# A change to a kernel

A Trainium2 kernel in raw Bass. Each change is traced through the code before it is run; then its result is given, and at the end why.

## The inputs

From the reference program:

~~~python
D_MODEL = 1024
BATCH = 1
SEQ = 256
DEPTH = 2
N_MEM = 256
HEAD_DIM = 64
EPS = 1e-6
MASK_VALUE = -1e9
LB_FLOOR = 1e-30
FOX_W = D_MODEL // 4
FOX_H = FOX_W // HEAD_DIM
FOX_BLOCK = 128
HG_W = D_MODEL // 4
HG_H = HG_W // HEAD_DIM
HG_K = HEAD_DIM
HG_V = HEAD_DIM
HG_CHUNK = 64
M2_W = D_MODEL // 2
M2_P = HEAD_DIM
M2_H = M2_W // M2_P
M2_G = 2
M2_N = 128
M2_CONV = 4
M2_CHUNK = 128
M2_CONV_CH = M2_W + 2 * M2_G * M2_N
D_MIX = FOX_W + HG_W + M2_W
IN_SPLITS = (FOX_W, FOX_W, FOX_W, FOX_H, HG_W, HG_W, HG_W, HG_W, M2_W, M2_CONV_CH, M2_H)
D_IN = 3 * FOX_W + FOX_H + 4 * HG_W + M2_W + M2_CONV_CH + M2_H
XA_H = 4
XA_D = D_MODEL // XA_H
D_FF = 128 * ((8 * D_MODEL // 3 + 127) // 128)
N_EXPERTS = 8
TOP_K = 2
MOE_BLOCK = 128
N_DENSE = (DEPTH + 1) // 2
N_MOE = DEPTH // 2
kernel_name = 'hybrid_fox_hgrn2_ssd_moe_trunk'
~~~

The reference program's inputs, by name, type and shape:

~~~text
x: float32 [1, 256, 1024]
mem: float32 [1, 256, 1024]
mix_norm_w: float32 [2, 1024]
w_in: float32 [2, 1024, 3340]
fox_f_bias: float32 [2, 4]
fox_norm_w: float32 [2, 256]
hg_lb_raw: float32 [2, 256]
hg_norm_w: float32 [2, 256]
m2_conv_w: float32 [2, 4, 1024]
m2_conv_b: float32 [2, 1024]
m2_dt_bias: float32 [2, 8]
m2_a_log: float32 [2, 8]
m2_d: float32 [2, 8]
m2_norm_w: float32 [2, 512]
w_out: float32 [2, 1024, 1024]
xa_norm_w: float32 [2, 1024]
xa_mem_norm_w: float32 [2, 1024]
xa_w_q: float32 [2, 1024, 1024]
xa_w_kv: float32 [2, 1024, 2048]
xa_w_o: float32 [2, 1024, 1024]
ffn_norm_w: float32 [2, 1024]
ffn_w1: float32 [1, 1024, 5632]
ffn_w2: float32 [1, 2816, 1024]
moe_router: float32 [1, 1024, 8]
moe_w1: float32 [1, 8, 1024, 5632]
moe_w2: float32 [1, 8, 2816, 1024]
final_norm_w: float32 [1024]
~~~

## The kernel

This version passes the check below. Parts that the changes do not touch are left out, as marked.

~~~python
from contextlib import ExitStack
import numpy as np
import concourse.bass as bass
from concourse import mybir
ALU = mybir.AluOpType
ACT = mybir.ActivationFunctionType
F32 = mybir.dt.float32
F32R = mybir.dt.float32r
U32 = mybir.dt.uint32
AX = mybir.AxisListType
P = 128
D = 1024
S = 256
NT = S // P
KT = D // P
DEPTH = 2
DFF = 2816
NF = DFF // P
NE = 8
# ... lines 20 to 24 left out
LEVELS = (1, 2, 4, 8, 16, 32, 64)
CW = 2048
RING = 4
XRING = 6
HRING = 3
PASSES = 2
# ... lines 31 to 34 left out
FFN_CHUNKS = W1_CHUNKS + W2_CHUNKS
# ... lines 36 to 71 left out
    for half in LEVELS:
# ... lines 73 to 75 left out
def build(nc, x, mem, par, con, lvl, lin_w, ffn_w, out):
    groups = []
    for layer in range(DEPTH):
# ... lines 79 to 84 left out
    def evac_count(g):
        return sum(by_dve(q) == by_dve(g) for q in groups[:GI[g] + 1] if q[0] != "w1")
    def chunk0(layer, name=None):
        base = layer * (LIN_CHUNKS + FFN_CHUNKS)
        return base + (LIN_CHUNKS if name is None else 2 * PIDX[name])
    MOE0 = chunk0(1)
    with ExitStack() as ctx:
        def sb(name, shape, dt=F32):
            return ctx.enter_context(nc.sbuf_tensor(name, shape, dt))[:]
        def sem(name):
            return ctx.enter_context(nc.semaphore(name))
# ... lines 96 to 98 left out
        def over(name, at, n):
            return nc.alloc_sbuf_tensor_at(name, [P, n], F32R, offset=arena_at + 4 * at)[:]
# ... lines 101 to 103 left out
        whi = sb("whi", [P, HRING, CW], F32R)
        h = sb("h", [P, NT, D])
        xn = sb("xn", [P, NT, D])
        xTh, xTl = sb("xTh", [P, KT, S], F32R), sb("xTl", [P, KT, S], F32R)
        mTh, mTl = sb("mTh", [P, KT * S], F32R), sb("mTl", [P, KT * S], F32R)
        memTh, memTl = (m.rearrange("p (k s) -> p k s", k=KT) for m in (mTh, mTl))
        xgh, xgl = (m.rearrange("p (e k s) -> p e k s", e=2, k=KT) for m in (mTh, mTl))
# ... lines 111 to 123 left out
        def carve(at, *shape):
            n = int(np.prod(shape))
            assert at + n <= ARENA, at + n
            v = arena[:, at:at + n]
            if len(shape) == 1:
                return v
            names = "abcd"[:len(shape)]
            return v.rearrange(f"p ({' '.join(names)}) -> p {' '.join(names)}",
                               **{c: s for c, s in zip(names[1:], shape[1:])})
        def const(name):
            return consts[:, CCOL[name][0]:CCOL[name][1]]
        def par_(name, layer=None):
            a, b = PCOL[name if layer is None else (name, layer)]
            return params[:, a:b]
# ... lines 138 to 170 left out
        qX = carve(0, KT, S)
        Px = carve(2048, 4 * NT, S)
        PTx = carve(11264, 4, 2, S)
        hTh, hTl = (over(name, at, NF * S).rearrange("p (f s) -> p f s", f=NF)
# ... lines 175 to 187 stand in the diff
        raw12 = small_(NT * 12).rearrange("p (t c) -> p t c", c=12)
        X12, AX12, EX12, Z12, ZZ12, PO12, SP12, A12 = (
            small_(NT * 12).rearrange("p (t c) -> p t c", c=12) for _ in range(8))
# ... lines 191 to 201 left out
        lg = small_(NT * NE).rearrange("p (t e) -> p t e", e=NE)
        top8 = small_(NT * 8).rearrange("p (t e) -> p t e", e=8)
        idx8 = small_(NT * 8).rearrange("p (t e) -> p t e", e=8)
        idxf = small_(NT * 8).rearrange("p (t e) -> p t e", e=8)
        gd = small_(NT)
        ge = small_(NT)
        gs = small_(NT)
        g12 = small_(2 * NT).rearrange("p (k t) -> p k t", k=2)
        oh = small_(NT * NE).rearrange("p (t e) -> p t e", e=NE)
        routed = small_(NT * NE).rearrange("p (t e) -> p t e", e=NE)
        gates = small_(NT * (NE + 1)).rearrange("p (t e) -> p t e", e=NE + 1)
        pos = small_(PASSES * NT * (NE + 1)).rearrange("p (r t e) -> p r t e", r=PASSES, t=NT)
        most = small_(1)
        over_flag = small_(1)
        pb = ctx.enter_context(nc.psum_tensor("pb", [P, 8, 512], F32))[:]
        slot_loaded = [sem(f"slot_loaded{i}") for i in range(RING)]
        hi_ready = sem("hi_ready")
        lo_ready = sem("lo_ready")
        w_used = sem("w_used")
# ... lines 221 to 235 left out
        lin_dve = sem("lin_dve")
# ... lines 237 to 280 left out
        g_ready = sem("g_ready")
        hT_hi = sem("hT_hi")
# ... lines 283 to 288 stand in the diff
        x_loaded = [sem(f"x_loaded{i}") for i in range(XRING)]
        sel_ready = sem("sel_ready")
        gathered = sem("gathered")
        xg_hi = sem("xg_hi")
        xg_lo = sem("xg_lo")
# ... lines 294 to 300 left out
        rt_lg = sem("rt_lg")
        rt_d = sem("rt_d")
        rt_e = sem("rt_e")
        fin_ready = sem("fin_ready")
        def moe_chunk(p):
            return MOE0 + p * NE * FFN_CHUNKS
        def projected(eng, name, layer):
            eng.wait_ge(w_used, chunk0(layer, name) + 2)
# ... lines 309 to 314 left out
        def _(sp):
# ... lines 316 to 318 left out
            def load(n, src):
                if n >= RING:
                    sp.wait_ge(w_used, n - RING + 1)
# ... lines 322 to 330 left out
            sp.wait_ge(w_used, chunk0(1, "xo0") + 1)
            def load_experts(p):
                with sp.Fori(0, NE // 2) as pair:
                    for e in range(2):
                        for c in range(FFN_CHUNKS):
                            m = e * FFN_CHUNKS + c
                            sp.wait_ge(w_used, pair * (2 * FFN_CHUNKS) + (moe_chunk(p) + m - XRING + 1))
                            sp.dma_start(xraw_slots[m % XRING], ffn_w[1 + pair * 2 + e, c]
                                         ).then_inc(x_loaded[m % XRING], 16)
            load_experts(0)
            sp.wait_ge(routed_ok, 1)
# ... lines 342 to 345 left out
            sp.dma_start(out.rearrange("b (t p) d -> p (b t) d", p=P), xn[:, :, :]).then_inc(out_sent, 16)
# ... lines 347 to 360 left out
        def _(act):
            split, squares = [0], [0]
            def split_to(n):
                while split[0] <= min(n, MOE0 - 1):
                    m = split[0]
                    act.wait_ge(slot_loaded[m % RING], 16 * (m // RING + 1))
                    if m >= HRING:
                        act.wait_ge(w_used, m - HRING + 1)
                    nc.scalar.activation(whi[:, m % HRING, :], raw[:, m % RING, :], ACT.Copy).then_inc(hi_ready, 1)
# ... lines 370 to 372 left out
            def mean_square(src, by_dve=True):
# ... lines 374 to 376 left out
                nc.scalar.activation(sq[:, 1, :], src[:, 1, :], ACT.Square, scale=D ** -0.5,
                                     accum_out=ssq[:, 1:2]).then_inc(sq_act, 1)
            act.wait_ge(x_in, 16)
            mean_square(h, False)
            act.wait_ge(lbx_ready, 1)
# ... lines 382 to 387 stand in the diff
                    for i in range(2):
                        k = 2 * b + i
                        ins = nc.scalar.activation(dst[:, k, :], pb[:, 4 + b, i * S:(i + 1) * S], ACT.Copy,
                                                   scale=w[:, k:k + 1])
                    ins.then_inc(xT_hi, 1)
            def take(name, layer, *ops):
                after(name, layer)
                projected(act, name, layer)
                b = bank(name, layer)
                for dst, a, z, func, scale, one in ops:
# ... lines 398 to 403 stand in the diff
                return ap.rearrange("p (b a) s -> p b (a s)", b=2)
            for layer in range(DEPTH):
# ... lines 406 to 419 left out
                nc.scalar.activation(EX12, AX12, ACT.Exp, scale=-1.0).then_inc(e12_ready, 1)
                nc.scalar.activation(hr, cols(hfT), ACT.Exp, scale=-1.0).then_inc(hg_e, 1)
# ... lines 422 to 458 left out
                nc.scalar.activation(xs, pb[:, 6:8, :], ACT.Copy).then_inc(m2_xs, 1)
# ... lines 460 to 486 left out
                nc.scalar.activation(PTx[:, 0:2, :, :].rearrange("p h m s -> p h (m s)"), pb[:, 4:6, :],
                                     ACT.Copy).then_inc(xa_pta, 1)
                for i in range(2):
                    act.wait_ge(xa_o, 2 * layer + i + 1)
# ... lines 491 to 496 stand in the diff
                    for j in range(NF // 2):
                        split_to(chunk0(0) + 2 * j + 1 + HRING)
                        act.wait_ge(w_used, chunk0(0) + 2 * j + 2)
                        b = 2 * (j % 2)
                        nc.scalar.activation(silu[:, j % 2, :, :], pb[:, b:b + 2, 0:S], ACT.Silu).then_inc(silu_ready, 1)
                        act.wait_ge(g_ready, j + 1)
# ... lines 503 to 526 stand in the diff
                                         ACT.Copy).then_inc(y_hi, 1)
                def selection_turned(expert):
                    act.wait_ge(selT_psum, expert + 1)
                    nc.scalar.activation(selT, pb[:, 6, 0:S], ACT.Copy).then_inc(selT_ready, 1)
                def two_experts(pair, last):
                    for e in range(2):
                        expert = pair * 2 + (e + p * NE)
                        lag = pair * 2 + (e + p * (NE + 1))
                        done = [HRING]
                        def split_experts(m):
                            while done[0] <= m and not (last and e * FFN_CHUNKS + done[0] >= 2 * FFN_CHUNKS):
                                c = e * FFN_CHUNKS + done[0]
                                at = pair * (2 * FFN_CHUNKS) + (moe_chunk(p) + c)
                                act.wait_ge(x_loaded[c % XRING], pair * (2 * FFN_CHUNKS // XRING * 16) + 16 * (
                                    c // XRING + 1 + p * NE * FFN_CHUNKS // XRING))
                                act.wait_ge(w_used, at - HRING + 1)
                                nc.scalar.activation(whi[:, (MOE0 + c) % HRING, :], xraw_slots[c % XRING],
                                                     ACT.Copy).then_inc(hi_ready, 1)
                                done[0] += 1
                        outputs_hi(expert)
                        for j in range(NF // 2):
                            split_experts(2 * j + 1 + HRING)
                            act.wait_ge(w_used, expert * FFN_CHUNKS + (MOE0 + 2 * j + 2))
                            nc.scalar.activation(xsilu[:, j % 2, :], pb[:, j % 2, 0:S], ACT.Silu).then_inc(silu_ready, 1)
                            if j >= 1:
                                hidden_hi(act, j - 1, expert)
                            if j == 1:
                                selection_turned(lag)
                            if j == 8:
                                gathered_hi(lag + 1, 1 - e)
                        split_experts(W1_CHUNKS + HRING)
                        hidden_hi(act, NF // 2 - 1, expert)
                        split_experts(FFN_CHUNKS - 1 + HRING)
                gathered_hi(p * (NE + 1), 0)
                with act.Fori(0, NE // 2 - 1) as pair:
                    two_experts(pair, False)
                two_experts(NE // 2 - 1, True)
                outputs_hi((p + 1) * NE)
                selection_turned(p * (NE + 1) + NE)
            def hidden_hi(eng, j, expert):
                eng.wait_ge(hid_turned, expert * (NF // 2) + (j + 1))
                nc.scalar.activation(hTh[:, 2 * j:2 * j + 2, 0:P],
                                     pb[:, 4 + j % 2, 0:2 * P].rearrange("p (f s) -> p f s", f=2),
                                     ACT.Copy).then_inc(hT_hi, 1)
            experts(0)
# ... lines 572 to 578 stand in the diff
        def _(pe):
            ident = const("ident")
            upto, after, before, ones = const("upto"), const("after"), const("before"), const("ones")
            ones_after = consts[:, CCOL["ones"][0]:CCOL["ones"][0] + 2 * P]
# ... lines 583 to 593 left out
            def split_product(o, lhs, rhs, first, last):
                (lh, ll), (rh, rl) = lhs, rhs
                nc.tensor.matmul(o, lh, rh, start=first, stop=False)
                nc.tensor.matmul(o, lh, rl, start=False, stop=False)
                return nc.tensor.matmul(o, ll, rh, start=False, stop=last)
            def parts(n):
                return whi[:, n % HRING, :], wlo[:, n % RING, :]
            def columns_ready(layer, what, k):
                pe.wait_ge(xT_lo, 4 * norm_no(layer, what) + k // 2 + 1)
            def project(name, layer, act_in, chunks=(0, 1), norm=None):
                g = GI[name, layer]
                prev = groups[g - 2]
                if 0 in chunks and g >= 2 and prev[0] != "w1":
                    pe.wait_ge(lin_dve if by_dve(prev) else lin_act, evac_count(prev))
                b = bank(name, layer)
                for c in chunks:
                    n = chunk0(layer, name) + c
                    pe.wait_ge(lo_ready, n + 1)
# ... lines 612 to 629 left out
                    mm.then_inc(w_used, 1)
            X, M = (xTh, xTl), (memTh, memTl)
            for layer in range(DEPTH):
# ... lines 633 to 638 left out
                pe.wait_ge(lin_act, evac_count(("fq_fk", layer)))
# ... lines 640 to 701 left out
                for hd in range(HG_H):
                    v = vtok[:, :, 256 + hd * DH:256 + (hd + 1) * DH]
                    at = 4 * (hd % 2) + 2 * (hd // 2)
# ... lines 705 to 783 left out
                if layer == 0:
                    pe.wait_ge(lin_dve, evac_count(("xo1", 0)))
                    for j in range(NF // 2):
# ... lines 787 to 789 left out
                        for i in range(2):
                            n = chunk0(0) + 2 * j + i
                            pe.wait_ge(lo_ready, n + 1)
# ... lines 793 to 800 left out
                            mm.then_inc(w_used, 1)
                    for c in range(W2_CHUNKS):
                        n = chunk0(0) + W1_CHUNKS + c
                        pe.wait_ge(hT_lo, c + 1)
                        pe.wait_ge(lo_ready, n + 1)
                        w = [part.rearrange("p (k m) -> p k m", k=2) for part in parts(n)]
                        for k in range(2):
                            f = 2 * c + k
                            for t in range(NT):
                                for half in range(2):
                                    mm = split_product(pb[:, 4 + 2 * t + half, :],
                                                       [part[:, f, t * P:(t + 1) * P] for part in (hTh, hTl)],
                                                       [part[:, k, half * 512:(half + 1) * 512] for part in w],
# ... lines 814 to 833 stand in the diff
                    pe.wait_ge(sel_ready, count + 1)
                    for k in range(KT):
                        for t in range(NT):
                            for i, part in enumerate((xnh, xnl)):
# ... lines 838 to 844 stand in the diff
                    mm.then_inc(selT_psum, 1)
                def spread_outputs(count, t):
                    if t == 0:
                        pe.wait_ge(selT_ready, count + 1)
                        pe.wait_ge(y_lo, count + 1)
                    else:
                        pe.wait_ge(ffn_added, count * 2 + 2)
# ... lines 852 to 857 left out
                pe.wait_ge(xn_lo, 1)
                gather(p * (NE + 1), 0)
                with pe.Fori(0, NE // 2) as pair:
                    for e in range(2):
                        expert = pair * 2 + (e + p * NE)
                        lag = pair * 2 + (e + p * (NE + 1))
                        def turn_hidden(j):
                            pe.wait_ge(g_ready, expert * (NF // 2) + (NF // 2 + j + 1))
# ... lines 866 to 868 left out
                            mm.then_inc(hid_turned, 1)
                        def ready(c):
# ... lines 871 to 880 stand in the diff
                                    mm = split_product(pb[:, j % 2, :], [part[:, e, k, :] for part in (xgh, xgl)],
                                                       [part[:, kk, :] for part in w], k == 0, k == KT - 1)
                                mm.then_inc(w_used, 1)
                            if j >= 1:
                                if j >= 3:
                                    pe.wait_ge(hT_lo, expert * (NF // 2) + (NF // 2 + j - 2))
# ... lines 887 to 893 left out
                            if j == 8:
                                pe.wait_ge(ffn_added, lag * 2 + 3)
                                gather(lag + 1, 1 - e)
                        for c in range(W2_CHUNKS):
                            w = [part.rearrange("p (k m) -> p k m", k=2) for part in ready(W1_CHUNKS + c)]
                            if c == 0:
                                pe.wait_ge(y_lo, lag + 1)
                            pe.wait_ge(hT_lo, expert * (NF // 2) + (NF // 2 + c + 1))
                            for k in range(2):
                                f = 2 * c + k
                                for half in range(2):
                                    mm = split_product(pb[:, 2 + half, :], [part[:, f, 0:P] for part in (hTh, hTl)],
                                                       [part[:, k, half * 512:(half + 1) * 512] for part in w],
                                                       f == 0, f == NF - 1)
                            mm.then_inc(w_used, 1)
                            if c == 0:
# ... lines 910 to 916 stand in the diff
            experts(0)
            pe.wait_ge(routed_ok, 1)
            more = pe.value_load(over_flag[0:1, :].bitcast(U32), min_val=0, max_val=1)
# ... lines 920 to 923 left out
        def _(dve):
            chain, split = [0], [0]
            V = nc.vector
            def link(ins):
                chain[0] += 1
                ins.then_inc(dve_c, 1)
                dve.wait_ge(dve_c, chain[0])
            def split_to(n):
                while split[0] <= min(n, MOE0 - 1):
                    m = split[0]
                    dve.wait_ge(hi_ready, m + 1)
                    V.tensor_tensor(wlo[:, m % RING, :], raw[:, m % RING, :], whi[:, m % HRING, :].bitcast(F32),
                                    ALU.subtract).then_inc(lo_ready, 1)
# ... lines 937 to 943 left out
            def rstd_of(src):
# ... lines 945 to 948 left out
                V.tensor_scalar(ssq[:, 0:NT], ssq[:, 0:NT], EPS, None, ALU.add).then_inc(ss_ready, 1)
# ... lines 950 to 955 left out
            def turn_out(no, hi, lo, w):
                for b in range(4):
                    dve.wait_ge(xT_hi, 4 * no + b + 1)
                    for i in range(2):
                        k = 2 * b + i
                        ins = V.scalar_tensor_tensor(out=lo[:, k, :], in0=pb[:, 4 + b, i * S:(i + 1) * S],
                                                     scalar=w[:, k:k + 1], in1=hi[:, k, :].bitcast(F32),
                                                     op0=ALU.mult, op1=ALU.subtract)
# ... lines 964 to 969 stand in the diff
                for t in (1, 0):
                    hh = h[:, t, half * 512:(half + 1) * 512]
                    V.tensor_tensor(hh, hh, pb[:, b + t, :], ALU.add).then_inc(lin_dve if t == 0 else (
                        rows_ready if half else half0_added), 1)
# ... lines 974 to 979 stand in the diff
                ins = V.tensor_tensor(lbe[:, 2 * l:2 * l + 2], rawlb[:, 2 * l:2 * l + 2], lb_s, ALU.subtract)
            ins.then_inc(lbx_ready, 1)
            dve.wait_ge(lbx_ready, 2)
            link(V.tensor_tensor(lb_s, lbe[:, 0:2], lbe[:, 2:4], ALU.add))
            link(V.reciprocal(lb_s, lb_s))
            for l in range(DEPTH):
                ins = V.tensor_tensor(lbe[:, 2 * l:2 * l + 2], lbe[:, 2 * l:2 * l + 2], lb_s, ALU.mult)
            link(ins)
            V.tensor_tensor(lb[:, 0:2], lbe[:, 0:2], lbe[:, 0:2], ALU.subtract)
            link(V.tensor_tensor(lb[:, 2:4], lbe[:, 0:2], lbe[:, 2:4], ALU.add))
            link(V.tensor_tensor(lb[:, 2:4], lb[:, 2:4], lbe[:, 0:2], ALU.subtract))
            V.tensor_scalar(lb1m, lb, -1.0, 1.0, ALU.mult, ALU.add)
            link(V.tensor_scalar(lbfl, lb, FLOOR, None, ALU.max))
            for layer in range(DEPTH):
                if layer == 0:
                    split_to(0)
                else:
                    normalise(h)
                turn_out(norm_no(layer, "mix"), xTh, xTl, par_("mix_w", layer))
# ... lines 999 to 1003 left out
                dve.wait_ge(lin_act, evac_count(("gate_small", layer)))
# ... lines 1005 to 1012 left out
                def convolve(half):
                    after(f"xbc{half}", layer)
                    dve.wait_ge(lin_act, evac_count((f"xbc{half}", layer)))
# ... lines 1016 to 1090 left out
                def exponents(lv):
# ... lines 1092 to 1094 left out
                    if lv < NL - 1:
                        half = LEVELS[lv - 1]
# ... lines 1097 to 1149 left out
                    ins = V.tensor_tensor(ALm[:, t, :, :], const("after").unsqueeze(1).to_broadcast([P, M2_H, P]),
                                          bc(A12[:, t, 4:12], P), ALU.mult)
# ... lines 1152 to 1185 left out
                V.tensor_scalar(ss[:, :, 8:10], ss[:, :, 8:10], 1.0 / 256, EPS, ALU.mult, ALU.add).then_inc(ss_ready, 1)
# ... lines 1187 to 1195 left out
                V.tensor_tensor(xn[:, :, 256:512], xn[:, :, 256:512], gate, ALU.mult).then_inc(xn_ready, 1)
# ... lines 1197 to 1202 left out
                dve.wait_ge(lin_dve, evac_count(("out1", layer)))
# ... lines 1204 to 1221 left out
                for i in range(2):
                    dve.wait_ge(xa_oh, 2 * layer + i + 1)
                    V.tensor_tensor(xTl[:, 4 * i:4 * i + 4, :].rearrange("p (b a) s -> p b (a s)", a=2),
                                    pb[:, 4 + 2 * i:6 + 2 * i, :],
                                    xTh[:, 4 * i:4 * i + 4, :].rearrange("p (b a) s -> p b (a s)", a=2).bitcast(F32),
                                    ALU.subtract).then_inc(xa_ol, 1)
# ... lines 1228 to 1233 stand in the diff
                after("xo1", layer)
                turn_out(norm_no(layer, "ffn"), xTh, xTl, par_("ffn_w", layer))
                if layer == 0:
                    for j in range(NF // 2):
# ... lines 1238 to 1244 left out
                        V.tensor_tensor(hTl[:, 2 * j:2 * j + 2, :], gated[:, j % 2, :, :],
                                        hTh[:, 2 * j:2 * j + 2, :].bitcast(F32), ALU.subtract).then_inc(hT_lo, 1)
                    split_to(chunk0(0) + FFN_CHUNKS - 2 + HRING)
                    dve.wait_ge(w_used, chunk0(0) + FFN_CHUNKS)
                    for t in (1, 0):
                        hh = h[:, t, :].rearrange("p (n c) -> p n c", c=512)
                        V.tensor_tensor(hh, hh, pb[:, 4 + 2 * t:6 + 2 * t, :],
# ... lines 1252 to 1312 stand in the diff
                                    yh.rearrange("p (a c) -> p a c", a=2).bitcast(F32),
                                    ALU.subtract).then_inc(y_lo, 1)
                def add_outputs(count, col, t):
                    dve.wait_ge(spread, count * 2 + (t + 1))
                    for half in range(2):
                        hh = h[:, t, half * 512:(half + 1) * 512]
                        ins = V.scalar_tensor_tensor(out=hh, in0=pb[:, 6 + half, :],
# ... lines 1320 to 1328 stand in the diff
                        lag = pair * 2 + (e + p * (NE + 1))
                        done = [HRING]
                        def split_experts(m):
                            while done[0] <= m and not (last and e * FFN_CHUNKS + done[0] >= 2 * FFN_CHUNKS):
                                c = e * FFN_CHUNKS + done[0]
                                dve.wait_ge(hi_ready, pair * (2 * FFN_CHUNKS) + (moe_chunk(p) + c + 1))
                                V.tensor_tensor(xlo_slots[c % XRING], xraw_slots[c % XRING], whi[:, (MOE0 + c) % HRING, :].bitcast(F32),
                                                ALU.subtract).then_inc(lo_ready, 1)
                                done[0] += 1
                        def hidden_lo(j):
                            dve.wait_ge(hT_hi, expert * (NF // 2) + (NF // 2 + j + 1))
                            V.tensor_tensor(hTl[:, 2 * j:2 * j + 2, 0:P],
                                            pb[:, 4 + j % 2, 0:2 * P].rearrange("p (f s) -> p f s", f=2),
                                            hTh[:, 2 * j:2 * j + 2, 0:P].bitcast(F32),
                                            ALU.subtract).then_inc(hT_lo, 1)
                        outputs_lo(lag)
                        for j in range(NF // 2):
                            split_experts(2 * j + 1 + HRING)
                            dve.wait_ge(silu_ready, expert * (NF // 2) + (NF // 2 + j + 1))
# ... lines 1348 to 1350 left out
                                hidden_lo(j - 1)
                            if j == 3:
# ... lines 1353 to 1359 stand in the diff
                                gathered_lo(lag + 1, 1 - e)
                        split_experts(W1_CHUNKS + HRING)
                        hidden_lo(NF // 2 - 1)
                        split_experts(FFN_CHUNKS - 1 + HRING)
                with dve.Fori(0, NE // 2 - 1) as pair:
                    two_experts(pair, False)
                two_experts(NE // 2 - 1, True)
                count = p * (NE + 1) + NE
                outputs_lo(count)
                add_outputs(count, NE, 0)
                add_outputs(count, NE, 1)
                dve.wait_ge(ffn_added, 1 + 2 * (NE + 1) * (p + 1))
# ... lines 1372 to 1378 stand in the diff
            for t in range(NT):
                ins = V.scalar_tensor_tensor(out=xn[:, t, :], in0=h[:, t, :], scalar=rstd[:, t:t + 1],
                                             in1=par_("final_w"), op0=ALU.mult, op1=ALU.mult)
            ins.then_inc(fin_ready, 1)
def kernel(**inputs):
# ... lines 1384 to 1408 left out
        cut = np.cumsum([0, 256, 256, 256, FOX_H, 256, 256, 256, 256, 512, 1024, M2_H])
# ... lines 1410 to 1428 left out
    ffn = np.stack([swiglu(a["ffn_w1"][0], a["ffn_w2"][0], False)] +
# ... lines 1430 to 1443 left out
~~~

## The check

Each version is built for the chip and then run in the instruction-level simulator with its race detector on. The run must end, and the outputs must be finite and agree with the reference within bounds. A version can fail by a data race, a semaphore race, a deadlock, NaN or inf, wrong values, a read of memory that it has not written, or a refusal by the build. The simulator fills memory that was never written with NaN and refuses most reads of bytes that still belong to an earlier tile.

## Change 1, to the kernel above

~~~diff
--- before.py
+++ after.py
@@ -175,13 +175,16 @@
                     for name, at in (("hTh", 0), ("hTl", NF * S)))
         silu = carve(11264, 2, 2, S)
         gated = carve(12288, 2, 2, S)
-        xfull = carve(0, KT, S)
         xsilu = carve(11264, 2, S)
         xgated = carve(11776, 2, S)
         sel = over("sel", 12288, 2 * NT * P).rearrange("p (e t s) -> p e t s", e=2, t=NT)
         xnh, xnl = (m.rearrange("p k s -> p (k s)").rearrange("p (t d) -> p t d", t=NT) for m in (xTh, xTl))
         yh, yl = over("yh", 12800, D), over("yl", 13824, D)
         selT = over("selT", 14848, S)
+        rank_before, rank_ones = over("rank_before", 15104, P), over("rank_ones", 15104 + P, P)
+        routed_r = over("routed_r", 15104 + 2 * P, NT * NE).rearrange("p (t e) -> p t e", e=NE)
+        router_hi, router_lo = (over(name, at, KT * NE).rearrange("p (k e) -> p k e", e=NE)
+                                for name, at in (("router_hi", 17440), ("router_lo", 17440 + KT * NE)))
         kvXr = nc.alloc_sbuf_tensor_at("kvXr", [P, 2, CW], F32R, offset=kvX_at)
         xraw_slots = [kvX[:, 0:CW], kvX[:, CW:2 * CW]] + [raw[:, (MOE0 + i) % RING, :] for i in range(RING)]
         xlo_slots = [kvXr[:, 0, :], kvXr[:, 1, :]] + [wlo[:, (MOE0 + i) % RING, :] for i in range(RING)]
@@ -283,6 +286,8 @@
         hT_lo = sem("hT_lo")
         xn_hi = sem("xn_hi")
         xn_lo = sem("xn_lo")
+        router_split = sem("router_split")
+        rank_tables = sem("rank_tables")
         rt_sum = sem("rt_sum")
         rt_rank = sem("rt_rank")
         routed_ok = sem("routed_ok")
@@ -382,6 +387,8 @@
             nc.scalar.activation(lbe, lbe, ACT.Exp).then_inc(lbx_ready, 1)
             split_to(0)
             act.wait_ge(tables_in, 32)
+            nc.scalar.activation(router_hi, par_("router").rearrange("p (k e) -> p k e", e=NE),
+                                 ACT.Copy).then_inc(router_split, 1)
             def turn_out(no, dst, w):
                 for b in range(4):
                     act.wait_ge(turned, 4 * no + b + 1)
@@ -398,6 +405,10 @@
                     src = pb[:, b:b + 2, a:z] if one is None else pb[:, b + one, a:z]
                     ins = nc.scalar.activation(dst, src, func, scale=scale)
                 ins.then_inc(lin_act, 1)
+            def first_chunk(p, c):
+                act.wait_ge(x_loaded[c], 16 * (1 + p * NE * FFN_CHUNKS // XRING))
+                act.wait_ge(w_used, moe_chunk(p) + c - HRING + 1)
+                nc.scalar.activation(whi[:, (MOE0 + c) % HRING, :], xraw_slots[c], ACT.Copy).then_inc(hi_ready, 1)
             def cols(ap):
                 return ap.rearrange("p a s -> p (a s)")
             def tiles(ap):
@@ -491,6 +502,11 @@
                     nc.scalar.activation(xTh[:, 4 * i:4 * i + 4, :].rearrange("p (b a) s -> p b (a s)", a=2),
                                          pb[:, 4 + 2 * i:6 + 2 * i, :], ACT.Copy).then_inc(xa_oh, 1)
                 after("xo1", layer)
+                if layer == DEPTH - 1:
+                    first_chunk(0, 0)
+                    first_chunk(0, 1)
+                    nc.scalar.activation(rank_before, const("before"), ACT.Copy)
+                    nc.scalar.activation(rank_ones, const("ones"), ACT.Copy).then_inc(rank_tables, 1)
                 mean_square(h)
                 turn_out(norm_no(layer, "ffn"), xTh, par_("ffn_w", layer))
                 if layer == 0:
@@ -503,24 +519,20 @@
                         nc.scalar.activation(hTh[:, 2 * j:2 * j + 2, :], gated[:, j % 2, :, :],
                                              ACT.Copy).then_inc(hT_hi, 1)
                     split_to(chunk0(0) + FFN_CHUNKS - 2 + HRING)
-            def first_chunks(p):
-                for c in range(HRING):
-                    act.wait_ge(x_loaded[c], 16 * (1 + p * NE * FFN_CHUNKS // XRING))
-                    act.wait_ge(w_used, moe_chunk(p) + c - HRING + 1)
-                    nc.scalar.activation(whi[:, (MOE0 + c) % HRING, :], xraw_slots[c], ACT.Copy).then_inc(hi_ready, 1)
-            first_chunks(0)
-            act.wait_ge(rt_sum, 1)
+            act.wait_ge(rt_lg, 1)
             nc.scalar.activation(xnh, xn, ACT.Copy).then_inc(xn_hi, 1)
+            first_chunk(0, 2)
             act.wait_ge(rt_d, 1)
             nc.scalar.activation(ge, gd, ACT.Exp).then_inc(rt_e, 1)
             def experts(p):
                 def gathered_hi(expert, e):
-                    act.wait_ge(gathered, expert + 1)
-                    for k in range(KT):
-                        w = par_("ffn_w", 1)
-                        ins = nc.scalar.activation(xgh[:, e, k, :], pb[:, 6 + k // 4, (k % 4) * P:(k % 4 + 1) * P],
-                                                   ACT.Copy, scale=w[:, k:k + 1])
-                    ins.then_inc(xg_hi, 1)
+                    w = par_("ffn_w", 1)
+                    for half in range(2):
+                        act.wait_ge(gathered, expert * 2 + (half + 1))
+                        for k in range(4 * half, 4 * half + 4):
+                            ins = nc.scalar.activation(xgh[:, e, k, :], pb[:, 6 + k // 4, (k % 4) * P:(k % 4 + 1) * P],
+                                                       ACT.Copy, scale=w[:, k:k + 1])
+                        ins.then_inc(xg_hi, 1)
                 def outputs_hi(expert):
                     act.wait_ge(w_used, expert * FFN_CHUNKS + MOE0)
                     nc.scalar.activation(yh.rearrange("p (a c) -> p a c", a=2), pb[:, 2:4, :],
@@ -572,7 +584,8 @@
             act.wait_ge(routed_ok, 1)
             more = act.value_load(over_flag[0:1, :].bitcast(U32), min_val=0, max_val=1)
             with act.If(more):
-                first_chunks(1)
+                for c in range(HRING):
+                    first_chunk(1, c)
                 experts(1)
             mean_square(h)
         @block.tensor
@@ -814,20 +827,24 @@
                                                        f == 0, f == NF - 1)
                         mm.then_inc(w_used, 1)
                     pe.wait_ge(ffn_added, 1)
-            router = par_("router").rearrange("p (k e) -> p k e", e=NE)
+            pe.wait_ge(router_split, 2)
+            for t in range(NT):
+                pe.wait_ge(lin_dve, evac_count((f"xo{t}", 1)))
+            for k in range(KT):
+                columns_ready(1, "ffn", k)
+                for t in range(NT):
+                    c = slice(t * P, (t + 1) * P)
+                    mm = split_product(pb[:, t, 0:NE], (xTh[:, k, c], xTl[:, k, c]),
+                                       (router_hi[:, k, :], router_lo[:, k, :]), k == 0, k == KT - 1)
+            mm.then_inc(rt_lg, 1)
+            pe.wait_ge(rank_tables, 1)
             pe.wait_ge(rt_sum, 1)
-            for t in range(NT):
-                for k in range(KT):
-                    mm = nc.tensor.matmul(pb[:, 4, t * NE:(t + 1) * NE], xfull[:, k, t * P:(t + 1) * P],
-                                          router[:, k, :], start=(k == 0), stop=(k == KT - 1))
-            mm.then_inc(rt_lg, 1)
-            pe.wait_ge(rt_sum, 2)
-            rank = pb[:, 5, :]
-            nc.tensor.matmul(rank[:, 0:NE], before, routed[:, 0, :], start=True, stop=True)
-            nc.tensor.matmul(rank[:, NE:2 * NE], ones, routed[:, 0, :], start=True, stop=False)
-            nc.tensor.matmul(rank[:, NE:2 * NE], before, routed[:, 1, :], start=False, stop=True)
-            nc.tensor.matmul(rank[:, 2 * NE:3 * NE], ones, routed[:, 0, :], start=True, stop=False)
-            nc.tensor.matmul(rank[:, 2 * NE:3 * NE], ones, routed[:, 1, :], start=False,
+            nc.tensor.matmul(pb[:, 2, 0:NE], rank_before, routed_r[:, 0, :], start=True, stop=True)
+            nc.tensor.matmul(pb[:, 2, NE:2 * NE], rank_ones, routed_r[:, 0, :], start=True, stop=False)
+            nc.tensor.matmul(pb[:, 2, NE:2 * NE], rank_before, routed_r[:, 1, :], start=False,
+                             stop=True).then_inc(rt_rank, 1)
+            nc.tensor.matmul(pb[:, 3, 0:NE], rank_ones, routed_r[:, 0, :], start=True, stop=False)
+            nc.tensor.matmul(pb[:, 3, 0:NE], rank_ones, routed_r[:, 1, :], start=False,
                              stop=True).then_inc(rt_rank, 1)
             def experts(p):
                 def gather(count, e):
@@ -838,7 +855,8 @@
                                 mm = nc.tensor.matmul(pb[:, 6 + k // 4, (k % 4) * P:(k % 4 + 1) * P],
                                                       part[:, t, k * P:(k + 1) * P], sel[:, e, t, :],
                                                       start=(t + i == 0), stop=(t + i == NT))
-                    mm.then_inc(gathered, 1)
+                        if k % 4 == 3:
+                            mm.then_inc(gathered, 1)
                 def turn_selection(count, e):
                     for t in range(NT):
                         mm = nc.tensor.transpose(pb[:, 6, t * P:(t + 1) * P], sel[:, e, t, :].bitcast(F32), ident)
@@ -871,10 +889,11 @@
                             pe.wait_ge(lo_ready, expert * FFN_CHUNKS + (MOE0 + c + 1))
                             n = MOE0 + e * FFN_CHUNKS + c
                             return whi[:, n % HRING, :], xlo_slots[(n - MOE0) % XRING]
-                        pe.wait_ge(xg_lo, lag + 1)
                         for j in range(NF // 2):
                             pe.wait_ge(g_ready, expert * (NF // 2) + (NF // 2 + max(0, j - 1)))
                             for c in range(2):
+                                if j == 0:
+                                    pe.wait_ge(xg_lo, lag * 2 + (c + 1))
                                 w = [part.rearrange("p (k m) -> p k m", k=KT // 2) for part in ready(2 * j + c)]
                                 for kk in range(KT // 2):
                                     k = c * (KT // 2) + kk
@@ -910,7 +929,7 @@
                                 pe.wait_ge(hT_lo, expert * (NF // 2) + (2 * (NF // 2) - 2))
                                 turn_hidden(NF // 2 - 1)
                 count = p * (NE + 1) + NE
-                pe.wait_ge(xg_lo, count + 1)
+                pe.wait_ge(xg_lo, count * 2 + 2)
                 turn_selection(count, 1)
                 spread_outputs(count, 0)
                 spread_outputs(count, 1)
@@ -964,6 +983,10 @@
                     ins.then_inc(xT_lo, 1)
             def bc(ap, n):
                 return ap.unsqueeze(2).to_broadcast([P, ap.shape[1], n])
+            def first_chunk(p, c):
+                dve.wait_ge(hi_ready, moe_chunk(p) + c + 1)
+                V.tensor_tensor(xlo_slots[c], xraw_slots[c], whi[:, (MOE0 + c) % HRING, :].bitcast(F32),
+                                ALU.subtract).then_inc(lo_ready, 1)
             def add_rows(name, layer, half):
                 projected(dve, name, layer)
                 b = bank(name, layer)
@@ -974,6 +997,9 @@
             dve.wait_ge(x_in, 16)
             normalise(h)
             dve.wait_ge(tables_in, 32)
+            dve.wait_ge(router_split, 1)
+            V.tensor_tensor(router_lo, par_("router").rearrange("p (k e) -> p k e", e=NE),
+                            router_hi.bitcast(F32), ALU.subtract).then_inc(router_split, 1)
             rawlb = par_("lb_raw")
             link(V.tensor_tensor(lb_s, rawlb[:, 0:2], rawlb[:, 2:4], ALU.max))
             for l in range(DEPTH):
@@ -1228,6 +1254,9 @@
                 after("xq1", layer)
                 add_rows("xo0", layer, 0)
                 after("xo0", layer)
+                if layer == DEPTH - 1:
+                    first_chunk(0, 0)
+                    first_chunk(0, 1)
                 add_rows("xo1", layer, 1)
                 dve.wait_ge(lin_dve, evac_count(("xo1", layer)))
                 normalise(h)
@@ -1252,61 +1281,63 @@
                                         ALU.add).then_inc(rows_ready if t else ffn_added, 1)
                     dve.wait_ge(ffn_added, 1)
             dve.wait_ge(xT_lo, 4 * norm_no(1, "ffn") + 4)
-            V.tensor_tensor(xfull, xTh.bitcast(F32), xTl.bitcast(F32), ALU.add).then_inc(rt_sum, 1)
-            def first_chunks(p):
-                for c in range(HRING):
-                    dve.wait_ge(hi_ready, moe_chunk(p) + c + 1)
-                    V.tensor_tensor(xlo_slots[c], xraw_slots[c], whi[:, (MOE0 + c) % HRING, :].bitcast(F32),
-                                    ALU.subtract).then_inc(lo_ready, 1)
-            dve.wait_ge(xn_hi, 1)
-            V.tensor_tensor(xnl, xn, xnh.bitcast(F32), ALU.subtract).then_inc(xn_lo, 1)
+            V.memset(gates, 0.0)
+            V.memset(pos, 4.0 * S)
+            V.memset(sel[:, 1, :, :].bitcast(F32), 0.0)
             dve.wait_ge(rt_lg, 1)
-            link(V.tensor_copy(lg, pb[:, 4, 0:NT * NE].rearrange("p (t e) -> p t e", e=NE)))
+            link(V.tensor_copy(lg, pb[:, 0:NT, 0:NE]))
             for t in range(NT):
                 link(V.max(top8[:, t, :], lg[:, t, :]))
                 link(V.max_index(idx8[:, t, :].bitcast(U32), top8[:, t, :], lg[:, t, :]))
-                V.tensor_copy(idxf[:, t, :], idx8[:, t, :].bitcast(U32))
-                ins = V.tensor_tensor(gd[:, t:t + 1], top8[:, t, 1:2], top8[:, t, 0:1], ALU.subtract)
-            ins.then_inc(rt_d, 1)
-            link(V.memset(gates, 0.0))
+                ins = V.tensor_copy(idxf[:, t, :], idx8[:, t, :].bitcast(U32))
+            link(ins)
             iota8 = const("iota")[:, 0:NE]
             for t in range(NT):
                 V.tensor_scalar(oh[:, t, :], iota8, idxf[:, t, 0:1], None, ALU.is_equal)
                 ins = V.tensor_scalar(lg[:, t, :], iota8, idxf[:, t, 1:2], None, ALU.is_equal)
             link(ins)
-            V.tensor_tensor(routed, oh, lg, ALU.add).then_inc(rt_sum, 1)
-            first_chunks(0)
+            V.tensor_tensor(routed_r, oh, lg, ALU.add).then_inc(rt_sum, 1)
+            link(V.tensor_tensor(routed, oh, lg, ALU.add))
+            link(V.tensor_scalar(routed, routed, -4.0 * S, 4.0 * S, ALU.mult, ALU.add))
+            V.tensor_tensor(gd, top8[:, :, 1], top8[:, :, 0], ALU.subtract).then_inc(rt_d, 1)
+            dve.wait_ge(xn_hi, 1)
+            V.tensor_tensor(xnl, xn, xnh.bitcast(F32), ALU.subtract).then_inc(xn_lo, 1)
+            dve.wait_ge(rt_rank, 1)
+            link(V.tensor_tensor(pos[:, 0, :, 0:NE], routed, pb[:, 2, 0:NT * NE].rearrange("p (t e) -> p t e", e=NE),
+                                 ALU.add))
+            def select_tokens(p, col, e):
+                for t in range(NT):
+                    ins = V.tensor_scalar(sel[:, e, t, :], const("iota"), pos[:, p, t, bass.ds(col, 1)], None,
+                                          ALU.is_equal)
+                ins.then_inc(sel_ready, 1)
+            def gathered_lo(count, e):
+                w = par_("ffn_w", 1)
+                for half in range(2):
+                    dve.wait_ge(xg_hi, count * 2 + (half + 1))
+                    for k in range(4 * half, 4 * half + 4):
+                        ins = V.scalar_tensor_tensor(
+                            out=xgl[:, e, k, :], in0=pb[:, 6 + k // 4, (k % 4) * P:(k % 4 + 1) * P],
+                            scalar=w[:, k:k + 1], in1=xgh[:, e, k, :].bitcast(F32), op0=ALU.mult, op1=ALU.subtract)
+                    ins.then_inc(xg_lo, 1)
+            select_tokens(0, 0, 0)
+            gathered_lo(0, 0)
+            first_chunk(0, 2)
             dve.wait_ge(rt_e, 1)
             link(V.tensor_scalar(gs, ge, 1.0, None, ALU.add))
             link(V.reciprocal(g12[:, 0, :], gs))
             link(V.tensor_tensor(g12[:, 1, :], g12[:, 0, :], ge, ALU.mult))
             for t in range(NT):
                 V.tensor_scalar(oh[:, t, :], oh[:, t, :], g12[:, 0, t:t + 1], None, ALU.mult)
-            link(V.tensor_scalar(lg[:, 0, :], lg[:, 0, :], g12[:, 1, 0:1], None, ALU.mult))
-            link(V.tensor_scalar(lg[:, 1, :], lg[:, 1, :], g12[:, 1, 1:2], None, ALU.mult))
-            link(V.tensor_tensor(gates[:, :, 1:NE + 1], oh, lg, ALU.add))
-            dve.wait_ge(rt_rank, 1)
-            link(V.memset(pos, 4.0 * S))
-            link(V.tensor_scalar(oh, routed, -4.0 * S, 4.0 * S, ALU.mult, ALU.add))
-            link(V.tensor_tensor(pos[:, 0, :, 0:NE], oh, pb[:, 5, 0:NT * NE].rearrange("p (t e) -> p t e", e=NE), ALU.add))
-            link(V.tensor_scalar(pos[:, 1, :, 0:NE], pos[:, 0, :, 0:NE], -float(P), None, ALU.add))
-            link(V.tensor_reduce(most, pb[:, 5, 2 * NE:3 * NE], AX.X, ALU.max))
-            V.tensor_scalar(over_flag.bitcast(U32), most, float(P), None, ALU.is_gt).then_inc(routed_ok, 1)
+                ins = V.tensor_scalar(lg[:, t, :], lg[:, t, :], g12[:, 1, t:t + 1], None, ALU.mult)
+            link(ins)
+            V.tensor_tensor(gates[:, :, 1:NE + 1], oh, lg, ALU.add)
+            V.tensor_scalar(pos[:, 1, :, 0:NE], pos[:, 0, :, 0:NE], -float(P), None, ALU.add)
+            dve.wait_ge(rt_rank, 2)
+            link(V.tensor_reduce(most, pb[:, 3, 0:NE], AX.X, ALU.max))
+            link(V.tensor_scalar(over_flag.bitcast(U32), most, float(P), None, ALU.is_gt))
+            V.memset(most, 0.0).then_inc(routed_ok, 1)
             dve.wait_ge(routed_ok, 1)
             def experts(p):
-                def select_tokens(col, e):
-                    for t in range(NT):
-                        ins = V.tensor_scalar(sel[:, e, t, :], const("iota"), pos[:, p, t, bass.ds(col, 1)], None,
-                                              ALU.is_equal)
-                    ins.then_inc(sel_ready, 1)
-                def gathered_lo(count, e):
-                    dve.wait_ge(xg_hi, count + 1)
-                    w = par_("ffn_w", 1)
-                    for k in range(KT):
-                        ins = V.scalar_tensor_tensor(
-                            out=xgl[:, e, k, :], in0=pb[:, 6 + k // 4, (k % 4) * P:(k % 4 + 1) * P],
-                            scalar=w[:, k:k + 1], in1=xgh[:, e, k, :].bitcast(F32), op0=ALU.mult, op1=ALU.subtract)
-                    ins.then_inc(xg_lo, 1)
                 def outputs_lo(count):
                     dve.wait_ge(y_hi, count + 1)
                     V.tensor_tensor(yl.rearrange("p (a c) -> p a c", a=2), pb[:, 2:4, :],
@@ -1320,9 +1351,10 @@
                                                      scalar=gates[:, t, bass.ds(col, 1)], in1=hh,
                                                      op0=ALU.mult, op1=ALU.add)
                     ins.then_inc(ffn_added, 1)
-                V.memset(sel[:, 1, :, :].bitcast(F32), 0.0)
-                select_tokens(0, 0)
-                gathered_lo(p * (NE + 1), 0)
+                if p:
+                    V.memset(sel[:, 1, :, :].bitcast(F32), 0.0)
+                    select_tokens(p, 0, 0)
+                    gathered_lo(p * (NE + 1), 0)
                 def two_experts(pair, last):
                     for e in range(2):
                         expert = pair * 2 + (e + p * NE)
@@ -1353,7 +1385,7 @@
                                 add_outputs(lag, pair * 2 + e, 0)
                             if j == 4:
                                 dve.wait_ge(selT_psum, lag + 1)
-                                select_tokens(pair * 2 + (e + 1), 1 - e)
+                                select_tokens(p, pair * 2 + (e + 1), 1 - e)
                             if j == 6:
                                 add_outputs(lag, pair * 2 + e, 1)
                             if j == 8:
@@ -1372,7 +1404,8 @@
             experts(0)
             more = dve.value_load(over_flag[0:1, :].bitcast(U32), min_val=0, max_val=1)
             with dve.If(more):
-                first_chunks(1)
+                for c in range(HRING):
+                    first_chunk(1, c)
                 experts(1)
             V.memset(ssq[:, 1:2], 0.0).then_inc(rows_ready, 1)
             rstd_of(h)
~~~

### Trace

1. The diff in order.
   - Names: `xfull` goes. `rank_before`, `rank_ones`, `routed_r` (arena columns 15104..15376) and `router_hi/lo` (17440..17568) arrive.
   - Semaphores `router_split`, `rank_tables`.
   - ACT: router split at the start, `first_chunk`, chunks 0 and 1 and the rank tables after `xo1`, `rt_lg` in place of `rt_sum`, `gathered_hi` in halves.
   - PE: router product in banks 0 and 1, ranks in banks 2 and 3, `gathered` twice per gather, `xg_lo` per half.
   - DVE: `router_lo`, early chunks, reordered routing, first selection and `gathered_lo(0, 0)` hoisted, the maximum read from bank 3, `if p`.

2. Arena. `sel` is 12288..12800, `yh` to 13824, `yl` to 14848, `selT` to 15104. `rank_before` is 15104..15232, `rank_ones` to 15360, `routed_r` to 15376. The printed MoE tiles are disjoint, with `hTh/hTl` at 0..11264 and the SiLU buffers at 11264..12032. `router_hi` occupies 17440..17504 and `router_lo` 17504..17568 from the start through both layers. The mixers' carves are left out, so a clash there cannot be shown.

3. Router tables. ACT waits `tables_in` and writes `router_hi` with `router_split` 1; DVE waits 1, subtracts, and raises it to 2; PE waits 2. The two increments are ordered. Both operands are F32R and written under F32R views, as are `rank_before`, `rank_ones` and `routed_r`.

4. Early chunks. With HRING = 3, ACT chunk 0 waits `w_used >= MOE0 - 2`, so chunk MOE0 - 3, the old occupant of its whi slot, is used. Chunk 1 waits MOE0 - 1, chunk 2 waits MOE0. Could DVE deadlock, since its chunks 0 and 1 stand before `add_rows("xo1")`? They need ACT, which needs PE to use chunk MOE0 - 2, the first of `xo1`. PE waits there on `groups[g - 2]`, not on `xo1`'s evacuation. DVE must already have split through MOE0 - 1 in `after("xo0")`, whose body is left out; the printed look-ahead elsewhere is `+ HRING`, which would cover it. No cycle appears. Slots 0 and 1 subtract in place in kvX, as before.

5. Router product. Bank t holds `pb[:, t, 0:8]`, one accumulation group per bank, so interleaving the two across k clears nothing of the other. The waits on `lin_dve` for `xo0` and `xo1` cover their evacuations. `columns_ready` reaches the last `xT_lo`. Overwriting `xTh` by `xnh` waits `rt_lg`; `xnl` follows `xn_hi`. PE's reads of both are finished.

6. Ranks. Bank 2 gets `before@r0` in columns 0:8, then `ones@r0 + before@r1` in 8:16. The Trainium skill's PSUM page states that a first matmul clears bits, not data, so columns 0:8 survive. The increment to `rt_rank` 1 is on the last bank 2 matmul; DVE may read bank 2 while PE writes bank 3. The increment to 2 covers bank 3, the totals. Expected positions: a routed token gets -1024 + 1024 + rank, an unrouted one 1024 + rank. Correct.

7. DVE routing order. The memsets of `gates`, `pos` and `sel[:, 1]` complete before the later `link`s pass. `idxf` is linked before `is_equal`. `routed_r` is written directly and `rt_sum` raised on it. `gd` reads linked `top8`. `pos[:, 0]` is linked before `select_tokens(0, 0, 0)`. `over_flag` is linked and then `routed_ok` rises on a later memset, so the loads see it. The `gates` and `pos[:, 1]` writes also precede that wait.

8. Half gathers. For count 0 the `gathered` values are 1 (k = 3, bank 6) and 2 (k = 7, bank 7). ACT reads bank 6 at 1 and DVE reads it at `xg_hi` 1 while ACT moves to bank 7. For count 4 they are 9 and 10, and for pass 1's first gather, count 9, they are 19 and 20. PE at j = 0 waits `lag*2 + 1` before k = 0..3 and `lag*2 + 2` before k = 4..7. The later transposes into bank 6 stand behind both. The end wait `count*2 + 2` is 18 for count 8. All match.

9. Hoisting. Does DVE's `gathered_lo(0, 0)` wait on something behind it? ACT needs `rt_lg`, `rt_d` and `gathered`. `rt_d` is raised before `xn_hi` is awaited. ACT chunk 2 needs only `w_used` MOE0. PE's gather needs `xn_lo` and `sel_ready` 1, both raised earlier on DVE. DVE chunk 2 comes next and PE needs it only later. No cycle. Pass 1 repeats the selection under `if p`.

10. Banks 2 and 3 at the start of the experts. ACT runs `gathered_hi(0, 0)` and then `outputs_hi(0)`, whose wait `w_used >= MOE0` is already met, reading `pb[:, 2:4, :]`. PE's rank writes precede the gather in matmul order, so they are complete. DVE's bank 2 read precedes `sel_ready`. But DVE's `tensor_reduce` of `pb[:, 3, 0:NE]` now stands after `gathered_lo(0, 0)`, with no edge to ACT's read. Both are reads, so no value is at risk from ordering alone, yet the skill's PSUM page says two engines reading one bank and quadrant together collide. In time, ACT's read of 1024 columns starts once `xg_hi` reaches 2 and lasts about one microsecond; DVE first does four gather subtractions, a 2048-element fp32 subtract of about 2.3 microseconds and the gate chain. The accesses are expected to be well apart, though nothing orders them.

11. Writes against bank 3. PE's first W2 matmul there waits `y_lo` 1, raised by DVE after the reduce. PE's first writes to banks 0 and 1 follow `rt_sum`, raised after the copy of `lg`. No write race is left.

12. Precision. The router sum drops only lo by lo, while the old code used fp32 on the rebuilt sum. The term is tiny; a flip of the second expert would need a near tie. The rank products are small integers, exact.

13. Weighing. Counts, slots and most bank handovers close. The riskiest new access is DVE's late bank 3 read against ACT's `outputs_hi(0)`: read against read, separated by DVE's long chain but not by a semaphore. The left-out arena users near 17440 are second. No write is unordered on the printed lines, so the forecast is a pass, with a bank conflict as the main alternative.

Verdict before the run: it passes the check (chance of passing: 68 in 100).

### Result

The version deadlocked.

~~~text
DeadlockException: Deadlock detected!
simulate(): machine quiescent with 30 timeline(s) still parked — deadlock:
  core 0 I-11415: parked on SemWait { wait: SyncWait { sync_type: semaphore, id: 172, ant_name: Some("router_split"), wait_mode: sem_ge_imm, wait_value: Some(1), wait_reg: None }, receive_overhead_ns: 7 }
  core 0 I-1377: parked on SemWait { wait: SyncWait { sync_type: semaphore, id: 119, ant_name: Some("ss_ready"), wait_mode: sem_ge_imm, wait_value: Some(2), wait_reg: None }, receive_overhead_ns: 35 }
[cut]
~~~

## Trying a fix

The line that waits for `router_split` at least 1 is the DVE's `dve.wait_ge(router_split, 1)`, the only printed wait for that value. It stands before the subtract whose `ins.then_inc(lbx_ready, 1)` first raises `lbx_ready`. ACT runs `act.wait_ge(lbx_ready, 1)`, the `Exp` over `lbe`, `split_to(0)`, and only then the copy that raises `router_split`. Each engine waits for an increment standing behind the other's wait: a cycle that the added DVE wait closes. Step 3 ordered only the `router_split` increments. The `ss_ready` line names no engine, and the message is cut; that waiter is likely parked downstream, since the DVE cannot raise later `ss_ready` counts. The repair can raise `lbx_ready` before the DVE's wait. Moving the DVE's subtract below the `lb` table leaves ACT's order intact.

~~~diff
--- before.py
+++ after.py
@@ -998,7 +998,4 @@
             normalise(h)
             dve.wait_ge(tables_in, 32)
-            dve.wait_ge(router_split, 1)
-            V.tensor_tensor(router_lo, par_("router").rearrange("p (k e) -> p k e", e=NE),
-                            router_hi.bitcast(F32), ALU.subtract).then_inc(router_split, 1)
             rawlb = par_("lb_raw")
             link(V.tensor_tensor(lb_s, rawlb[:, 0:2], rawlb[:, 2:4], ALU.max))
@@ -1017,4 +1014,7 @@
             V.tensor_scalar(lb1m, lb, -1.0, 1.0, ALU.mult, ALU.add)
             link(V.tensor_scalar(lbfl, lb, FLOOR, None, ALU.max))
+            dve.wait_ge(router_split, 1)
+            V.tensor_tensor(router_lo, par_("router").rearrange("p (k e) -> p k e", e=NE),
+                            router_hi.bitcast(F32), ALU.subtract).then_inc(router_split, 1)
             for layer in range(DEPTH):
                 if layer == 0:
~~~

The DVE now raises `lbx_ready` to 1 and waits for ACT's 2 before it waits for `router_split`. ACT's path from there to the router copy needs only `slot_loaded[0]` and `tables_in`, so the cycle is open. Counts and tiles stay the same, and PE awaits `router_split` 2 much later. The deadlock came so early that it could hide a clash in the left-out arena carves near 17440 or 15104, or a fault in the reordered routing. Chance of passing: 76 in 100.

The patched version failed with a data race.

~~~text
PsumBankConflict: PSUM bank conflict (core 0): DVE READ(pb) and the earlier Activation READ(pb) both use PSUM bank 3, partitions 0-31, and nothing orders them: the earlier instruction is Activation instruction #337 and engine DVE is only synchronized with Activation instructions through #336. Two engines may not access one 2048-byte PSUM bank within the same 32-partition quadrant at the same time, reads included and whether or not their bytes overlap (here partitions 0-127 on Activation and 0-127 on DVE): the bank is one single-ported RAM per partition and the hardware does not arbitrate. On trn2 the NEFF runs to completion and NRT reports TRAINIUM_NC_ERROR_TYPE_PSUM_COLLISION (NRT_EXEC_COMPLETED_WITH_ERR, code 1004), a colliding read can return corrupted data and a colliding Activation or DVE write is mostly dropped; measured for every pairing of a PE write, an Activation read or write and a DVE read or write in one block, clean across quadrants and across banks. Order the two with a semaphore wait, or put them on different banks. (neuron-cc's scheduler fences such pairs, in a pass 
~~~

### A second try, on top of the first

The first fault is gone: the run passes the `router_split` deadlock and shows a second fault that it hid, the one step 10 describes. ACT's `outputs_hi(0)` reads `pb[:, 2:4, :]` as soon as `gathered_hi(0, 0)` is done, since `w_used` has already reached `MOE0`. The DVE's `tensor_reduce` of `pb[:, 3, 0:NE]` now stands after `gathered_lo(0, 0)`, whose `xg_hi` waits cover ACT's gathers but not its next read, which is likely Activation #337. Both read bank 3. The repair must order the two or put them on different banks. ACT's read already follows `sel_ready` through PE's `gathered`, so placing the reduce before `select_tokens(0, 0, 0)` orders it without a new semaphore. The bank 2 read already stands there. The message is cut after the conflict.

~~~diff
--- before.py
+++ after.py
@@ -1320,4 +1320,6 @@
                             scalar=w[:, k:k + 1], in1=xgh[:, e, k, :].bitcast(F32), op0=ALU.mult, op1=ALU.subtract)
                     ins.then_inc(xg_lo, 1)
+            dve.wait_ge(rt_rank, 2)
+            link(V.tensor_reduce(most, pb[:, 3, 0:NE], AX.X, ALU.max))
             select_tokens(0, 0, 0)
             gathered_lo(0, 0)
@@ -1333,6 +1335,4 @@
             V.tensor_tensor(gates[:, :, 1:NE + 1], oh, lg, ALU.add)
             V.tensor_scalar(pos[:, 1, :, 0:NE], pos[:, 0, :, 0:NE], -float(P), None, ALU.add)
-            dve.wait_ge(rt_rank, 2)
-            link(V.tensor_reduce(most, pb[:, 3, 0:NE], AX.X, ALU.max))
             link(V.tensor_scalar(over_flag.bitcast(U32), most, float(P), None, ALU.is_gt))
             V.memset(most, 0.0).then_inc(routed_ok, 1)
~~~

The linked reduce completes before `sel_ready` rises; PE's gather waits for that, and ACT's `gathered_hi(0, 0)` waits for the gather before `outputs_hi(0)`. PE raises `rt_rank` 2 with its second bank 3 matmul, before that gather, so no cycle arises. `most` is linked long before `over_flag` reads it. Counts stay the same. A later conflict in the half gathers, or wrong values, could still be hidden, since the run stopped at the start of the experts. Chance of passing: 83 in 100.

The patched version passed the check.

The last run confirms both moves together: the cycle and the unordered bank 3 reads are cured (not run on a chip). No semaphore was added. The first selection now also waits for the totals and the maximum, which the change had put behind the first gather. Another place would be ACT waiting for `routed_ok` before the pass 0 `outputs_hi(0)`. The first try's remark about the `ss_ready` waiter is a guess at left-out lines.

## Why change 1 failed

Each engine runs its own stream in order, so a wait holds back every increment behind it. Without DVE's new wait the original kernel had no such cycle. A chip would hang too. The second rule, from the Trainium skill's PSUM page, is that two engines may not access one bank and quadrant at once, reads included. Before the change the maximum was read from bank 5, ahead of the first selection.

The trace in hindsight. Step 3 describes its lines rightly but missed the deadlock: "ACT waits `tables_in` and writes `router_hi` with `router_split` 1; DVE waits 1, subtracts, and raises it to 2". It checked the order of the two increments and assumed that ACT could reach the first. Steps 4 and 9 looked for cycles only around the early chunks and the hoisted gather.

Step 10 found the second fault but weighed it wrongly. Its "Both are reads, so no value is at risk from ordering alone" is false: colliding reads raise `PSUM_COLLISION` and mostly return wrong data. Estimated durations order nothing, and the run after the first try stopped on this pair. Step 13's forecast of a pass rests on both errors.

Step 4 omitted that the early chunks also wait on `x_loaded`, and step 9's "ACT chunk 2 needs only `w_used` MOE0" is false for the same reason. Step 2 gives the SiLU buffers as 11264..12032, but `xgated = carve(11776, 2, S)` ends at 12288. That is where `sel` begins, so the tiles are still disjoint.

To carry over. When a change adds a producer on one engine and a wait for it on another, list every earlier wait on the producer's engine and check that none needs, directly or through another engine, an increment which the waiting engine issues after the new wait. Let a semaphore, not an estimated duration, keep two engines' accesses to one PSUM bank and quadrant apart, reads included, or put them in different banks.
